# A change to a kernel

A Trainium2 kernel in Tile for eight cores. Each change is traced through the code before it is run; then its result is given, and at the end why.

## The inputs

From the reference program:

~~~python
D_MODEL = 1024
BATCH = 1
SEQ = 1024
DEPTH = 1
D_PLE = 256
RET_HEAD_DIM = 128
RET_WIDTH = D_MODEL // 2
RET_HEADS = RET_WIDTH // RET_HEAD_DIM
RET_CHUNK = 128
RWKV_HEAD_DIM = 64
RWKV_WIDTH = D_MODEL - RET_WIDTH
RWKV_HEADS = RWKV_WIDTH // RWKV_HEAD_DIM
DECAY_LORA = 64
AAA_LORA = 64
GATE_LORA = 128
D_FF = ((8 * D_MODEL + 3 * 256 - 1) // (3 * 256)) * 256
RET_COLS = 4 * RET_WIDTH
RWKV_COLS = 3 * RWKV_WIDTH + DECAY_LORA + AAA_LORA + GATE_LORA
IN_COLS = RET_COLS + RWKV_COLS
NORM_EPS = 1e-6
RET_GN_EPS = 1e-5
RWKV_GN_EPS = 64e-5
kernel_name = "hybrid_retention_rwkv7_parallel_heads"
_first_inputs = setup_float32
_narrow_inputs = setup_float32
~~~

The reference program's inputs, by name, type and shape, before any split over the cores:

~~~text
x: bfloat16 [1, 1024, 1024]
p: bfloat16 [1, 1, 1024, 256]
norm_mix_w: bfloat16 [1, 1024]
w_in: bfloat16 [1, 1024, 3840]
ret_norm_w: bfloat16 [1, 512]
rw_mu: bfloat16 [1, 1792]
rw_w0: bfloat16 [1, 512]
rw_w2: bfloat16 [1, 64, 512]
rw_a0: bfloat16 [1, 512]
rw_a2: bfloat16 [1, 64, 512]
rw_g2: bfloat16 [1, 128, 512]
rw_k_k: bfloat16 [1, 512]
rw_k_a: bfloat16 [1, 512]
rw_r_k: bfloat16 [1, 8, 64]
rw_ln_w: bfloat16 [1, 512]
rw_ln_b: bfloat16 [1, 512]
w_o: bfloat16 [1, 1024, 1024]
norm_ffn_w: bfloat16 [1, 1024]
w_gate: bfloat16 [1, 1024, 2816]
w_up: bfloat16 [1, 1024, 2816]
w_down: bfloat16 [1, 2816, 1024]
norm_ple_w: bfloat16 [1, 1024]
w_ple_gate: bfloat16 [1, 1024, 1024]
w_ple_up: bfloat16 [1, 256, 1024]
final_norm_w: bfloat16 [1024]
~~~

## The kernel

This version passes the check below. Parts that the changes do not touch are left out, as marked.

~~~python
from contextlib import ExitStack
import numpy as np
import ml_dtypes
import concourse.bass as bass
from concourse import mybir
from concourse.libnrt import PhysicalAddress
from concourse.replica_groups import get_dma_mask_from_physical, logical_to_physical_core_id
BF = mybir.dt.bfloat16
F32 = mybir.dt.float32
ALU = mybir.AluOpType
ACT = mybir.ActivationFunctionType
ALL8 = ("core_a", "core_b", "hbm")
GROUPS = [list(range(8))]
LC = 0.5 * float(np.exp(-0.5))
def input_shard_spec():
    return {
        "x": (None, ALL8, None),
        "p": (None, None, ALL8, None),
        "rw_w0": (None, ALL8),
        "rw_a0": (None, ALL8),
        "rw_k_k": (None, ALL8),
        "rw_k_a": (None, ALL8),
# ... lines 23 to 31 left out
    ident = np.eye(128, dtype=np.float32)
# ... lines 33 to 43 left out
    idc = np.concatenate([ident[:64, :64], ident[:64, :64]], axis=0)
# ... lines 45 to 60 left out
def kernel(tc, ins, outs):
    nc = tc.nc
    out = outs[0]
    V, S, G, PE, SP = nc.vector, nc.scalar, nc.gpsimd, nc.tensor, nc.sync
# ... lines 65 to 70 left out
    def mm(o, l, r, start=True, stop=True, skip=False):
        return PE.matmul(o, lhsT=l, rhs=r, start=start, stop=stop, skip_group_check=skip)
    chain = []
    def wdma(o, i, window=2):
        ins_ = SP.dma_start(out=o, in_=i)
        if len(chain) >= window:
            tc.add_manual_dep(
                ins_.ins,
                chain[-window].ins.name,
                mybir.DependencyInfo(mybir.DependencyClass.Sync, mybir.DependencyReason.DATA),
                reason="prefetch window",
            )
        chain.append(ins_)
        return ins_
    wpool = tc.sbuf_pool(name="weights", bufs=1, side="right")
    pool = tc.sbuf_pool(name="keep", bufs=1)
    with wpool as wp, pool as kp, ExitStack() as wu_stack, tc.psum_pool(name="ps1", bufs=1) as pp:
        wg = wp.tile([128, 8, 2816], BF, name="wg")
        wo = wp.tile([128, 8, 1024], BF, name="wo")
        pack = kp.tile([128, 898], BF, name="pack")
        xo = kp.tile([128, 1024], BF, name="xo")
        nmr = kp.tile([8, 128], BF, name="nmr")
        vr = kp.tile([19, 128], BF, name="vr")
        va = kp.tile([6, 128], BF, name="va")
        vecf = kp.tile([128, 40], F32, name="vecf")
        mixT = [kp.tile([128, 4, 128], BF, name=f"mixT{h}") for h in range(2)]
        up = kp.tile([128, 1024], BF, name="up")
        gsb = kp.tile([128, 512], BF, name="gsb")
        ones = kp.tile([128, 128], BF, name="ones")
        mhalf = kp.tile([128, 8], F32, name="mhalf")
        eps = kp.tile([128, 4], F32, name="eps")
        fnw = kp.tile([128, 1024], BF, name="fnw")
        ident = pack[:, 0:128]
# ... lines 104 to 110 left out
        idc = pack[:, 834:898]
# ... lines 112 to 115 left out
        with tc.sbuf_pool(name="p1", bufs=1) as p1, ExitStack() as pm_stack:
            pm = pm_stack.enter_context(tc.sbuf_pool(name="pm", bufs=1, side="right"))
            w5 = pm.tile([128, 8, 128], BF, name="w5")
            w4 = pm.tile([128, 8, 128], BF, name="w4")
            w3 = pm.tile([128, 8, 128], BF, name="w3")
            wq = pm.tile([128, 8, 128], BF, name="wq")
            wk = pm.tile([128, 8, 128], BF, name="wk")
            w5g = p1.tile([128, 8, 128], BF, name="w5g")
            wgate = p1.tile([128, 8, 512], BF, name="wgate")
            trig = pm.tile([128, 1024], BF, name="trig")
            rmask = p1.tile([128, 128], BF, name="rmask")
            rcol = p1.tile([128, 3], F32, name="rcol")
            wa2 = p1.tile([128, 64], BF, name="wa2")
            g2 = p1.tile([128, 512], BF, name="g2")
            po = p1.tile([128, 256], BF, name="po")
            wpu = p1.tile([128, 2, 1024], BF, name="wpu")
            lnw = p1.tile([128, 64], BF, name="lnw")
            lnb = p1.tile([128, 64], BF, name="lnb")
            rnw = p1.tile([128, 512], BF, name="rnw")
# ... lines 135 to 143 left out
            sq0 = pm.tile([128, 1024], BF, name="sq0", tag="e2", bufs=4)
            st = p1.tile([128, 8], F32, name="st")
            S.activation(sq0[:], xo[:], ACT.Square, accum_out=st[:, 0:1])
            def late(o, i):
                S.dma_start(out=o, in_=i)
            def twice(n):
                return vr[n : n + 1, :].rearrange("o (h f) -> o h f", h=2)
            def dup(v):
                return v.unsqueeze(1).broadcast_to([1, 2, 64])
            SP.dma_start(out=w5[:], in_=win[:, :, 3584:3712])
            SP.dma_start(out=w4[:, :, 0:64], in_=win[:, :, bass.ds(2048 + pid * 64, 64)])
# ... lines 155 to 168 left out
            late(twice(2), dup(ins["rw_r_k"][0, 0:1, :]))
            wdma(w3[:, :, 64:128], win[:, :, bass.ds(3072 + pid * 64, 64)], 1)
            wdma(w3[:, :, 0:64], win[:, :, bass.ds(1024 + pid * 64, 64)])
            wdma(wk[:], win[:, :, bass.ds(512 + (pid // 2) * 128, 128)])
            wdma(wgate[:, 6:8], win[:, 6:8, 1536:2048])
# ... lines 174 to 193 left out
            def wload(dst, src, kn=4, window=2, lo=0, hi=2816):
                for f0 in range(lo, hi, 512):
                    fn = min(512, 2816 - f0)
                    for k in range(0, 8, kn):
                        wdma(dst[:, k : k + kn, f0 : f0 + fn], src[:, k : k + kn, f0 : f0 + fn], window)
            wload(wg, wgr, 4, 3)
            if True:
                def bank(n, b, dt=F32, w=512):
                    return pp.tile([128, w], dt, name=n, tag=f"b{b}", bufs=1)
                class Two:
                    def __init__(self, n, b):
                        self.t = [bank(f"{n}_{h}", b + h) for h in range(2)]
                    def __getitem__(self, idx):
                        p, f = idx
                        h = f.start // 512
                        return self.t[h][p, f.start - 512 * h : f.stop - 512 * h]
                ALLP = slice(0, 128)
                xnA = pm.tile([128, 9, 8, 128], BF, name="xnA")
                V.memset(xnA[:, 0, :, 127:128], 0.0)
                lrA = pm.tile([128, 9, 128], BF, name="lrA")
                V.memset(lrA[:, 0, 127:128], 0.0)
                V.tensor_scalar(st[:, 1:2], st[:, 0:1], 1.0 / 1024, 1e-6, op0=ALU.mult, op1=ALU.add)
                G.tensor_tensor(st[:, 2:3], st[:, 1:2], mhalf[:, 0:1], op=ALU.pow)
                xn = pm.tile([128, 1024], BF, name="xn", tag="e2", bufs=4)
                V.tensor_scalar(xn[:], xo[:], st[:, 2:3], None, op0=ALU.mult)
                pnm = bank("pnm", 1, BF, 40)
                PE.transpose(pnm[:, 0:8], nmr[:], ident[0:8, 0:8])
                V.tensor_copy(vecf[:, 16:24], pnm[:, 0:8])
                pt = bank("ptx", 0, BF, 1024)
                for k in range(8):
                    PE.transpose(pt[:, k * 128 : (k + 1) * 128], xn[:, k * 128 : (k + 1) * 128], ident)
                xnO = p1.tile([128, 8, 128], BF, name="xnO")
                lrO = p1.tile([128, 128], BF, name="lrO")
                plr = bank("plr", 2, F32, 128)
                for z in range(2):
                    K = slice(4 * z, 4 * z + 4)
                    V.tensor_tensor(
                        xnO[:, K],
                        pt[:, 512 * z : 512 * z + 512].rearrange("p (k t) -> p k t", k=4),
                        vecf[:, 16 + 4 * z : 20 + 4 * z].unsqueeze(2).broadcast_to([128, 4, 128]),
                        op=ALU.mult,
                    )
# ... lines 236 to 245 left out
                gw = p1.tile([128, 512], BF, name="gw")
                gth = p1.tile([128, 512], BF, name="gth", tag="s_kn", bufs=1)
# ... lines 248 to 250 left out
                gsum = p1.tile([128, 512], BF, name="gsum")
                S.copy(gsum[:], psg[:])
                pva = bank("pva", 3, BF, 40)
                PE.transpose(pva[:, 0:6], va[:], ident[0:6, 0:6])
                om = p1.tile([128, 10], F32, name="om")
                V.tensor_scalar(om[:, 1:3], pva[:, 0:2], -1.0, 1.0, op0=ALU.mult, op1=ALU.add)
                V.tensor_copy(vecf[:, 1:3], pva[:, 0:2])
                V.tensor_scalar(om[:, 4:6], pva[:, 2:4], 0.5, None, op0=ALU.mult)
                V.tensor_scalar(om[:, 0:1], pva[:, 4:5], -1.0, 1.0, op0=ALU.mult, op1=ALU.add)
                V.tensor_copy(vecf[:, 0:1], pva[:, 4:5])
                V.tensor_scalar(om[:, 6:7], pva[:, 5:6], -1.0, None, op0=ALU.mult)
                V.tensor_scalar(om[:, 9:10], pva[:, 5:6], 0.5, None, op0=ALU.mult)
                rkw = p1.tile([128, 2], BF, name="rkw")
                dg = [p1.tile([128, 128], BF, name=f"dg{i}") for i in range(2)]
                def columns():
                    V.tensor_copy(vecf[:, 3:4], pvr[:, 0:1])
                    V.tensor_copy(vecf[:, 7:9], pvr[:, 1:3])
                    V.tensor_scalar(om[:, 3:4], vecf[:, 3:4], -1.0, 1.0, op0=ALU.mult, op1=ALU.add)
                    V.tensor_scalar(om[:, 7:8], vecf[:, 7:8], 0.5, None, op0=ALU.mult)
                    V.tensor_scalar(om[:, 8:9], vecf[:, 7:8], -0.5, 1.0, op0=ALU.mult, op1=ALU.add)
                    V.tensor_scalar(rkw[:], half, vecf[:, 8:9], None, op0=ALU.mult)
                    V.memset(om[0:64, 3:4], 1.0)
                    V.memset(vecf[0:64, 3:4], 0.0)
                prevc = p1.tile([128, 8], BF, name="prevc")
                queue = []
                def fil(n):
                    for _ in range(min(n, len(queue))):
                        queue.pop(0)()
                def proj_one(dst, w, h, k):
                    mm(
                        dst[:].rearrange("p (r t) -> p r t", r=4),
                        w[:, k, 0:128],
                        xnA[:, 1 + 4 * h : 5 + 4 * h, k, :],
                        start=(k == 0),
                        stop=(k == 7),
                    )
                def proj(dst, w, h, ks=range(8)):
                    for k in ks:
                        proj_one(dst, w, h, k)
                def wt(n):
                    return p1.tile([128, 512], BF, name=n, tag="s_" + n, bufs=1)
                def c64(n, tag, bufs=2):
                    return p1.tile([128, 8, 64], BF, name=n, tag=tag, bufs=bufs)
                def flat(t):
                    return t[:].rearrange("p c t -> p (c t)")
                def f32(n):
                    return p1.tile([128, 512], F32, name=n, tag="f", bufs=5)
                def s1(n):
                    return p1.tile([128, 512], BF, name=n, tag="s_" + n, bufs=1)
                t5 = pm.tile([128, 1024], BF, name="t5", tag="e2", bufs=4)
                h5 = pm.tile([128, 1024], BF, name="h5", tag="e2", bufs=4)
                vraw = pm.tile([128, 1026], BF, name="vraw")
                sq, at, am, bt, m_, kt, rt, rkk = (wt(n) for n in ("sq", "at", "am", "bt", "m_", "kt", "rt", "rkk"))
                XT12 = c64("XT12", "XT12", 1)
                k2 = m_
                ta, Gp, Gi, Gf = (s1(n) for n in ("ta", "Gp", "Gi", "Gf"))
                r_ = p1.tile([128, 512], BF, name="r_")
                k_ = p1.tile([128, 512], BF, name="k_")
                vtok = p1.tile([128, 8, 128], BF, name="vtok")
                Wa = p1.tile([128, 8, 128], BF, name="Wa")
                dgg = [p1.tile([128, 128], BF, name=f"dgg{i}") for i in range(2)]
                gdb = p1.tile([128, 128], BF, name="gdb")
                n2 = p1.tile([128, 2, 4], F32, name="n2")
                M2 = p1.tile([128, 8, 64], BF, name="M2")
                onesf = p1.tile([128, 1], F32, name="onesf")
                V.memset(onesf[:], 1.0)
                V.memset(vraw[:, 0:2], 0.0)
                rot = {}
                psqk = {}
                raw = {}
                def q_proj(nm, w, b, k):
                    if k == 0:
                        psqk[nm] = bank("ps" + nm, b)
                    mm(
                        psqk[nm][:].rearrange("p (r t) -> p r t", r=4),
                        w[:, k, 0:128],
                        xnA[:, bass.ds(1 + 4 * (pid % 2), 4), k, :],
                        start=(k == 0),
                        stop=(k == 7),
                    )
                    if k == 7:
                        raw[nm] = pm.tile([128, 512], BF, name="raw" + nm)
                        S.copy(raw[nm][:], psqk[nm][:])
                def products(nm, E):
                    rc = pm.tile([128, 512], BF, name="rc" + nm)
                    rs2 = pm.tile([128, 512], BF, name="rs" + nm)
                    E.tensor_tensor(rc[:], raw[nm][:], trig[:, 0:512], op=ALU.mult)
                    E.tensor_tensor(rs2[:], raw[nm][:], trig[:, 512:1024], op=ALU.mult)
                    rot[nm] = (rc, rs2)
                mine = p1.tile([128, 2, 512], BF, name="mine")
                rr = p1.tile([128, 2, 2, 512], BF, name="rr")
                def rope(n, nm, sc, b):
                    rc, rs2 = rot[nm]
                    pr = bank("pr" + nm, b)
                    mm(pr[:], ident, rc[:], stop=False)
                    mm(pr[:], rotm, rs2[:], start=False)
                    if n:
                        S.activation(mine[:, n, :], pr[:], ACT.Copy, scale=sc)
                    else:
                        V.tensor_scalar(mine[:, n, :], pr[:], sc, None, op0=ALU.mult)
                def chunk(n, c):
                    return rr[:, c // 4, n, (c % 4) * 128 : (c % 4) * 128 + 128]
# ... lines 353 to 370 left out
                def v_tok(g):
                    pv = bank(f"pv{g}", 6 + g)
                    for c in range(4 * g, 4 * g + 4):
                        O = slice((c % 4) * 128, (c % 4) * 128 + 128)
                        mm(pv[:, O], vraw[:, 2 + c * 128 : 130 + c * 128], dg[0][:], stop=False)
                        mm(pv[:, O], vraw[:, 1 + c * 128 : 129 + c * 128], dg[1][:], start=False)
                    S.copy(vtok[:, 4 * g : 4 * g + 4, :].rearrange("p c t -> p (c t)"), pv[:])
                def gd_gate():
                    psd = bank("psd", 0, F32, 132)
                    for k in range(8):
                        mm(psd[:, 1:129], w5g[:, k, :], xnO[:, k, :], start=(k == 0), stop=(k == 7))
                    for k in range(8):
                        mm(psd[:, 0:1], w5g[:, k, :], prevc[:, k : k + 1], start=(k == 0), stop=(k == 7))
                    gdc = p1.tile([128, 130], BF, name="gdc")
                    S.copy(gdc[:, 0:129], psd[:, 0:129])
                    return gdc
                def gd_finish(gdc):
                    psd2 = bank("psd2", 7, F32, 128)
                    mm(psd2[:], dgg[0][:], gdc[:, 1:129], stop=False)
                    mm(psd2[:], dgg[1][:], gdc[:, 0:128], start=False)
                    S.activation(gdb[:], psd2[:], ACT.Tanh, scale=0.5)
                mats = {}
                held = {}
                def masked_mm(nm, lh, rh, g, b):
                    if nm not in mats:
                        mats[nm] = p1.tile([128, 8, 128], BF, name=nm + "T", tag="m_" + nm, bufs=1)
                    psm = held[nm, g] = bank(f"psm{nm}{g}", b)
                    for c in range(4 * g, 4 * g + 4):
                        H, t0 = where(c)
                        T = slice(t0, t0 + 128)
                        mm(psm[:, (c % 4) * 128 : (c % 4) * 128 + 128], lh[H, T], rh[H, T])
                def masked_op(nm, mask, g, split=False):
                    dst, psm = mats[nm], held[nm, g]
                    G4 = slice(4 * g, 4 * g + 4)
                    mb = mask.unsqueeze(1).broadcast_to([128, 4, 128])
                    if split:
                        S.copy(dst[:, G4].rearrange("p c t -> p (c t)"), psm[:])
                        G.tensor_tensor(dst[:, G4], dst[:, G4], mb, op=ALU.mult)
                    else:
                        V.tensor_tensor(dst[:, G4], psm[:].rearrange("p (c t) -> p c t", c=4), mb, op=ALU.mult)
                def masked(nm, lh, rh, mask, g, b):
                    masked_mm(nm, lh, rh, g, b)
                    masked_op(nm, mask, g)
                def low_block(X21):
                    p21 = bank("p21", 0, BF)
                    for c in range(8):
                        PE.transpose(p21[0:64, c * 64 : c * 64 + 64], X21[P2, c, :], ident[P2, P2])
                    S.copy(XT12[0:64].rearrange("p c t -> p (c t)"), p21[0:64, :])
                def w_keys():
                    pta = bank("pta", 5, BF)
                    for j in range(4):
                        PE.transpose(pta[:, j * 128 : (j + 1) * 128], at[:, j * 128 : (j + 1) * 128], ident)
                    V.tensor_tensor(
                        Wa[:, :, 0:64].rearrange("p (g j) f -> p g j f", g=2),
                        pta[:].rearrange("p (j g f) -> p g j f", j=4, g=2),
                        n2[:].unsqueeze(3).broadcast_to([128, 2, 4, 64]),
                        op=ALU.mult,
                    )
                def w_values():
                    psq = bank("psq0", 5)
                    for c in range(8):
                        mm(psq[:, c * 64 : (c + 1) * 64], mats["ak"][:, c, :], vtok[:, c, 64:128])
                    for g in range(2):
                        G4 = slice(4 * g, 4 * g + 4)
                        V.tensor_tensor(Wa[:, G4, 64:128], psq[:, 256 * g : 256 * g + 256].rearrange("p (c f) -> p c f", c=4), n2b[:, G4], op=ALU.mult)
                def tokens(nm, src, b):
                    ptt = bank("pt" + nm, b, BF)
                    for j in range(4):
                        PE.transpose(ptt[:, j * 128 : (j + 1) * 128], src[:, j * 128 : (j + 1) * 128], ident)
                    mats[nm] = ptt
                def tokens_keep(nm):
                    tk = p1.tile([128, 4, 128], BF, name=nm)
                    S.copy(tk[:].rearrange("p j f -> p (j f)"), mats[nm][:])
                    mats[nm] = tk
                def where(c):
                    g, j = divmod(c, 4)
                    return slice(64 * g, 64 * g + 64), j * 128
                def block_mm(dst, lh, rh, start=True):
                    for c in range(8):
                        for b in range(2):
                            B = slice(64 * b, 64 * b + 64)
                            mm(dst[B, c * 64 : c * 64 + 64], lh[B, c, :], rh[B, c, :], start=start, skip=not start)
# ... lines 453 to 455 left out
                def shift5(h):
                    C = slice(h * 512, (h + 1) * 512)
                    if h == 0:
                        V.tensor_scalar(t5[:, C], lrf[:, 128 + 512 * h : 640 + 512 * h], om[:, 1:2], None, op0=ALU.mult)
                    V.tensor_scalar(h5[:, C], lrf[:, 127 + 512 * h : 639 + 512 * h], vecf[:, 1:2], None, op0=ALU.mult)
                    V.tensor_tensor(h5[:, C], h5[:, C], t5[:, C], op=ALU.add)
                    S.activation(h5[0:64, C], h5[0:64, C], ACT.Tanh)
                def scale4(s, h):
                    P, H = slice(64 * s, 64 * s + 64), slice(64 * h, 64 * h + 64)
                    S.activation(t4[s][H, :], ps4[h][P, :], ACT.Copy, scale=om[P, 0:1])
                def shift4(s, h):
                    P, H = slice(64 * s, 64 * s + 64), slice(64 * h, 64 * h + 64)
                    hh = (r_, k_)[s]
                    if h == 0:
                        V.tensor_copy(hh[H, 0:1], t4[s][H, 0:1])
                    else:
                        V.scalar_tensor_tensor(hh[H, 0:1], ps4[0][P, 511:512], vecf[P, 0:1], t4[s][H, 0:1], op0=ALU.mult, op1=ALU.add)
                    V.scalar_tensor_tensor(hh[H, 1:512], ps4[h][P, 0:511], vecf[P, 0:1], t4[s][H, 1:512], op0=ALU.mult, op1=ALU.add)
                def lora(h):
                    H = slice(64 * h, 64 * h + 64)
                    mm(psz[H, :], wa2[0:64, :], h5[0:64, h * 512 : (h + 1) * 512])
                    mm(psa[H, :], wa2[64:128, :], h5[64:128, h * 512 : (h + 1) * 512])
                S.activation(t5[:, 512:1024], lrf[:, 640:1152], ACT.Copy, scale=om[:, 1:2])
                shift5(0)
                shift5(1)
                psz = bank("psz", 4)
                psa = bank("psa", 5)
                for h in range(2):
                    proj(ps4[h], w4, h, range(4))
                lora(0)
                lora(1)
                for h in range(2):
                    proj(ps4[h], w4, h, range(4, 8))
                thz = f32("thz")
                S.activation(thz[:], psz[:], ACT.Tanh, scale=0.5, bias=om[:, 4:5])
                S.activation(ta[:], psa[:], ACT.Tanh, scale=0.5, bias=om[:, 5:6])
                S.activation(Gp[:], thz[:], ACT.Exp, scale=LC, bias=eps[:, 3:4])
                G.tensor_scalar(Gp[:], Gp[:], om[:, 6:7], None, op0=ALU.mult)
                G.tensor_scalar(am[:], ta[:], om[:, 9:10], om[:, 9:10], op0=ALU.mult, op1=ALU.add)
                gcum, gc = f32("gcum"), f32("gc")
                gv = gcum[:].rearrange("p (j t) -> p j t", j=4)
                cmid = p1.tile([128, 5], F32, name="cmid")
                V.tensor_tensor_scan(gcum[:], thz[:], onesf[:].broadcast_to([128, 512]), 0.0, op0=ALU.add, op1=ALU.add)
                V.tensor_copy(cmid[:, 0:4].unsqueeze(2), gv[:, :, 63:64])
                V.tensor_tensor(gc[:].rearrange("p (j t) -> p j t", j=4), gv, cmid[:, 0:4].unsqueeze(2).broadcast_to([128, 4, 128]), op=ALU.subtract)
                scale4(1, 0)
                shift4(1, 0)
                scale4(1, 1)
                S.activation(Gi[:], gc[:], ACT.Exp, scale=LC)
                G.tensor_tensor(am[:], am[:], Gi[:], op=ALU.mult)
                shift4(1, 1)
                S.activation(Gf[:], gc[:], ACT.Exp, scale=-LC)
                S.activation(sq[:], k_[:], ACT.Square, scale=om[:, 6:7])
                V.tensor_tensor(Gp[:], Gp[:], Gf[:], op=ALU.mult)
                V.tensor_tensor(at[:], k_[:], Gp[:], op=ALU.mult)
                V.tensor_tensor(bt[:], k_[:], am[:], op=ALU.mult)
                scale4(0, 0)
                scale4(0, 1)
                ps3 = [bank(f"ps3{h}", 6 + h) for h in range(2)]
                proj(ps3[0], w3, 0)
                pvr = bank("pvr", 0, BF, 40)
                PE.transpose(pvr[:, 0:3], vr[0:3, :], ident[0:3, 0:3])
                columns()
                G.tensor_scalar(m_[:], ta[:], om[:, 7:8], om[:, 8:9], op0=ALU.mult, op1=ALU.add)
                proj(ps3[1], w3, 1)
                G.tensor_tensor(k2[:], k_[:], m_[:], op=ALU.mult)
                G.tensor_tensor(kt[:], k2[:], Gi[:], op=ALU.mult)
                G.tensor_scalar(dgg[0][:], ident, om[:, 2:3], None, op0=ALU.mult)
                G.tensor_scalar(dgg[1][:], ident, vecf[:, 2:3], None, op0=ALU.mult)
                G.tensor_copy(XT12[64:128], idc[64:128].unsqueeze(1).broadcast_to([64, 8, 64]))
                k_items = [lambda k=k: q_proj("k", wk, 0, k) for h in range(1) for k in range(8)]
                q_items = [lambda k=k: q_proj("q", wq, 1, k) for h in range(1) for k in range(8)]
                queue += k_items + q_items
                pn = bank("pn", 0, F32, 16)
                for j in range(4):
                    mm(pn[:, 2 * j : 2 * j + 2], sq[:, j * 128 : (j + 1) * 128], half)
                V.tensor_scalar(n2[:], pn[:, 0:8].rearrange("p (j h) -> p h j", h=2), 1e-24, None, op0=ALU.max)
                V.reciprocal(n2[:], n2[:])
                n2c = n2[:].rearrange("p h j -> p (h j)")
                n2b = n2c.unsqueeze(2).broadcast_to([128, 8, 64])
                V.tensor_tensor(M2[:], gtc.unsqueeze(1).broadcast_to([128, 8, 64]), n2b, op=ALU.mult)
                P2 = slice(64, 128)
                X = c64("x0", "X")
                psx = [bank(f"psx{g}", 4 + g) for g in range(2)]
                for g in range(2):
                    for c in range(4 * g, 4 * g + 4):
                        H, t0 = where(c)
                        for b in range(2):
                            T = slice(t0 + 64 * b, t0 + 64 * b + 64)
                            mm(psx[g][64 * b : 64 * b + 64, (c % 4) * 64 : (c % 4) * 64 + 64], at[H, T], bt[H, T])
                for g in range(2):
                    G4 = slice(4 * g, 4 * g + 4)
                    V.tensor_tensor(X[:, G4], psx[g][:, 0:256].rearrange("p (c t) -> p c t", c=4), M2[:, G4], op=ALU.mult)
                for h in range(2):
                    S.copy(vraw[:, 2 + h * 512 : 514 + h * 512], ps3[h][:])
                fil(6)
                pxt = bank("pxt", 5, BF)
                for c in range(8):
                    for b in range(2):
                        B = slice(64 * b, 64 * b + 64)
                        PE.transpose(pxt[B, c * 64 : c * 64 + 64], X[B, c, :], ident[B, B])
                XT = c64("xt0", "XT")
                S.copy(flat(XT), pxt[:])
                shift4(0, 0)
                shift4(0, 1)
                TT = c64("tt0", "TT")
                V.tensor_tensor(TT[:], XT[:], idc.unsqueeze(1).broadcast_to([128, 8, 64]), op=ALU.add)
                V.tensor_scalar(dg[0][:], ident, om[:, 3:4], None, op0=ALU.mult)
                V.tensor_scalar(dg[1][:], ident, vecf[:, 3:4], None, op0=ALU.mult)
                fil(3)
                psX, psXT = bank("psX", 2), bank("psXT", 3)
                psT = bank("psT", 4)
                for lev in range(1, 6):
                    block_mm(psX, XT, X)
                    Xn = c64(f"x{lev}", "X")
                    V.tensor_copy(flat(Xn), psX[:])
                    if lev < 5:
                        block_mm(psXT, X, XT)
                        XTn = c64(f"xt{lev}", "XT")
                        S.copy(flat(XTn), psXT[:])
                        XT = XTn
                    if lev == 1:
                        mm(psT[:], ident, flat(TT), skip=True)
                    else:
                        block_mm(psT, X, TT, start=False)
                        TT = c64(f"tt{lev - 1}", "TT")
                        S.copy(flat(TT), psT[:])
                    X = Xn
                    if lev == 1:
                        w_keys()
                        fil(2)
                        products("k", G)
                        G.tensor_tensor(rt[:], r_[:], Gf[:], op=ALU.mult)
                        G.tensor_tensor(rkk[:], r_[:], k2[:], op=ALU.mult)
                    elif lev == 2:
                        masked("ak", kt, at, lt, 0, 6)
                    elif lev == 3:
                        masked("ak", kt, at, lt, 1, 7)
                        v_tok(0)
                        X21 = c64("X21", "X21", 1)
                        ps21 = [bank(f"ps21{g}", (0, 5)[g], F32, 256) for g in range(2)]
                        for c in range(8):
                            H, t0 = where(c)
                            mm(ps21[c // 4][P2, (c % 4) * 64 : (c % 4) * 64 + 64], at[H, t0 + 64 : t0 + 128], bt[H, t0 : t0 + 64])
                    elif lev == 4:
                        v_tok(1)
                        for g in range(2):
                            G4 = slice(4 * g, 4 * g + 4)
                            V.tensor_tensor(X21[P2, G4], ps21[g][P2, :].rearrange("p (c t) -> p c t", c=4), n2b[P2, G4], op=ALU.mult)
                    else:
                        low_block(X21)
                        V.tensor_copy(prevc[:].unsqueeze(1), xnA[:, bass.ds(pid, 1), :, 127])
                        w_values()
                        rope(0, "k", 128.0**-0.5, 6)
                block_mm(psT, X, TT, start=False)
                TT = c64("tt5", "TT")
                S.copy(flat(TT), psT[:])
                pn2 = bank("pn2", 7, F32, 16)
                for j in range(4):
                    mm(pn2[:, 2 * j : 2 * j + 2], rkk[:, j * 128 : (j + 1) * 128], rkw[:])
                swap_halves(0)
                fil(2)
                bv = p1.tile([128, 8, 64], BF, name="bv", tag="s_ta", bufs=1)
                sb = p1.tile([128, 2, 4], F32, name="sb")
                V.tensor_copy(sb[:], pn2[:, 0:8].rearrange("p (j h) -> p h j", h=2))
                G.tensor_tensor(bv[:], vtok[:, :, 64:128], sb[:].rearrange("p h j -> p (h j)").unsqueeze(2).broadcast_to([128, 8, 64]), op=ALU.mult)
                G.tensor_tensor(bv[:], bv[:], lnb[:].unsqueeze(1).broadcast_to([128, 8, 64]), op=ALU.add)
                wu_box = []
                yra = p1.tile([128, 8, 64], BF, name="yra")
                yr = p1.tile([128, 8, 64], BF, name="yr", tag="s_Gi", bufs=1)
                rktok = p1.tile([128, 8, 128], BF, name="rktok")
                Rf = p1.tile([128, 8, 64], F32, name="Rf", tag="f", bufs=5)
                Rb = p1.tile([128, 8, 64], BF, name="Rb", tag="s_Gp", bufs=1)
                sm = p1.tile([128, 8, 128], BF, name="sm")
                def ret_tokens(b):
                    pk = bank("pk", b, BF, 1024)
                    for c in range(8):
                        PE.transpose(pk[:, c * 128 : (c + 1) * 128], chunk(0, c), ident)
                    mats["pk"] = pk
                def ret_update():
                    psU = bank("psU", 4)
                    for c in range(7):
                        mm(psU[:, c * 64 : (c + 1) * 64], rktok[:, c, :], vtok[:, c, 0:64])
                    return psU
                def ret_state(c):
                    if c == 0:
                        V.tensor_copy(Rf[:, 1, :], psU[:, 0:64])
                    else:
                        V.scalar_tensor_tensor(Rf[:, c + 1, :], Rf[:, c, :], rcol[:, 2:3], psU[:, c * 64 : (c + 1) * 64], op0=ALU.mult, op1=ALU.add)
                def ret_scores(g):
                    pss[g] = bank(f"pss{g}", g)
                    for j in range(4):
                        mm(pss[g][:, j * 128 : (j + 1) * 128], chunk(0, 4 * g + j), chunk(1, 4 * g + j))
                def ret_mask(g):
                    G4 = slice(4 * g, 4 * g + 4)
                    mb = rmask[:].unsqueeze(1).broadcast_to([128, 4, 128])
                    V.tensor_tensor(sm[:, G4], sm[:, G4], mb, op=ALU.mult)
                pss = {}
                def ret_out():
                    psR = bank("psR", 0)
                    for c in range(8):
                        O = slice(c * 64, (c + 1) * 64)
                        mm(psR[:, O], sm[:, c, :], vtok[:, c, 0:64], stop=(c == 0))
                        if c > 0:
                            mm(psR[:, O], chunk(1, c), Rb[:, c, :], start=False)
                    S.activation(flat(yr), psR[:], ACT.Copy, scale=rcol[:, 1:2])
                pT = p1.tile([128, 256], BF, name="pT")
                def rwkv_gate():
                    psg2 = bank("psg2", 1)
                    mm(psg2[:], gdb[:], g2[:], stop=False)
                    mm(psg2[:], ones[:], g2[:], start=False)
                    mats["g"] = psg2
                def ple_in():
                    ptp = bank("ptp", 7, BF, 256)
                    for k in range(2):
                        PE.transpose(ptp[:, k * 128 : (k + 1) * 128], po[:, k * 128 : (k + 1) * 128], ident)
                    S.copy(pT[:], ptp[:])
                def ple_up(h):
                    psu = bank(f"psu{h}", (7, 2)[h])
                    for k in range(2):
                        mm(psu[:], pT[:, k * 128 : (k + 1) * 128], wpu[:, k, h * 512 : (h + 1) * 512], start=(k == 0), stop=(k == 1))
                    mats["u", h] = psu
                def ple_keep(h):
                    S.activation(up[:, h * 512 : h * 512 + 512], mats["u", h][:], ACT.Copy, scale=0.5)
                W = Wa
                R2 = p1.tile([128, 8, 128], BF, name="R2", tag="m_ak", bufs=1)
                L1, L2 = slice(0, 64), slice(64, 128)
                pw = Two("pw", 2)
                def split_copy(dst, src, P):
                    V.tensor_copy(dst[P, 0:4, :].rearrange("p c f -> p (c f)"), src[P, 0:512])
                    S.copy(dst[P, 4:8, :].rearrange("p c f -> p (c f)"), src[P, 512:1024])
                for c in range(8):
                    mm(pw[L1, c * 128 : (c + 1) * 128], TT[L1, c, :], W[L1, c, :])
                split_copy(W, pw, L1)
                ph = p1.tile([64, 12], F32, name="ph")
                V.tensor_tensor(ph[0:64, 0:3], cmid[0:64, 1:4], cmid[0:64, 0:3], op=ALU.subtract)
                V.tensor_tensor(ph[0:64, 8:9], gcum[0:64, 511:512], cmid[0:64, 3:4], op=ALU.subtract)
                V.tensor_copy(ph[0:64, 9:10], cmid[64:128, 0:1])
                V.tensor_tensor(ph[0:64, 3:4], ph[0:64, 8:9], ph[0:64, 9:10], op=ALU.add)
                V.tensor_tensor(ph[0:64, 4:7], cmid[64:128, 1:4], cmid[64:128, 0:3], op=ALU.subtract)
                S.activation(ph[0:64, 0:7], ph[0:64, 0:7], ACT.Exp, scale=-LC)
                tokens("bk", bt, 0)
                fil(1)
                pw2 = Two("pw2", 4)
                for c in range(8):
                    mm(pw2[L2, c * 128 : (c + 1) * 128], XT12[:, c, :], W[:, c, :])
                split_copy(R2, pw2, L2)
                tokens_keep("bk")
                tokens("kk", kt, 7)
                fil(1)
                for c in range(8):
                    mm(pw[L2, c * 128 : (c + 1) * 128], TT[L2, c, :], R2[L2, c, :])
                split_copy(W, pw, L2)
                tokens_keep("kk")
                masked_mm("rb", bt, rt, 0, 6)
                masked_op("rb", le, 0)
                btok, ktok = mats["bk"], mats["kk"]
                fil(1)
                HT = p1.tile([64, 8, 128], BF, name="HT")
                MT = p1.tile([64, 8, 64], BF, name="MT", tag="s_Gf", bufs=1)
                mv = p1.tile([128, 8, 2], F32, name="mv")
                ysb = p1.tile([128, 8, 64], BF, name="ysb", tag="s_am", bufs=1)
                rs = p1.tile([128, 8], F32, name="rs")
                nb = p1.tile([128, 8], F32, name="nb")
# ... lines 720 to 727 left out
                def ys(c):
                    return psY[c // 4][:, (c % 4) * 64 : (c % 4) * 64 + 64]
                for c in range(8):
                    g, j = divmod(c, 4)
                    O = slice(c * 64, (c + 1) * 64)
# ... lines 733 to 736 left out
                def h_out(g):
                    psH[g] = bank(f"psH{g}", (6, 1)[g])
                    mm(psH[g][0:64, :], sel1 if g else sel0, rt[:], skip=True)
                    for c in range(4 * g, 4 * g + 4):
                        mm(psH[g][0:64, (c % 4) * 128 : (c % 4) * 128 + 128], W[:, c, 0:64], rbT[:, c, :], start=False, skip=True)
                    S.copy(HT[:, 4 * g : 4 * g + 4, :].rearrange("p j t -> p (j t)"), psH[g][0:64, :])
                def stats(cs, between=None):
                    bs = {}
                    for c in cs:
                        bs[c] = p1.tile([128, 6], F32, name=f"bs{c}", tag="bs", bufs=4)
                        V.bn_stats(bs[c][:], ys(c))
                        if between:
                            between(c)
                    for c in cs:
                        V.bn_aggr(mv[:, c, :], bs[c][:])
                def scales(g):
                    Q = slice(4 * g, 4 * g + 4)
                    V.tensor_scalar(nb[:, Q], mv[:, Q, 1], 64e-5, None, op0=ALU.add)
                    G.tensor_tensor(rs[:, Q], nb[:, Q], mhalf[:, 0:4], op=ALU.pow)
                ymid = p1.tile([128, 4, 64], F32, name="ymid")
                def normalise(cs):
                    Q = slice(cs[0], cs[-1] + 1)
                    V.scalar_tensor_tensor(nb[:, Q], mv[:, Q, 0], -1.0, rs[:, Q], op0=ALU.mult, op1=ALU.mult)
                    yield
                    for c in cs:
                        S.activation(ysb[:, c, :], ys(c), ACT.Identity, scale=rs[:, c : c + 1], bias=nb[:, c : c + 1])
                def affine(Q):
                    n = Q.stop - Q.start
                    V.tensor_tensor(ysb[:, Q], ysb[:, Q], lnw[:].unsqueeze(1).broadcast_to([128, n, 64]), op=ALU.mult)
                    V.tensor_tensor(ysb[:, Q], ysb[:, Q], bv[:, Q], op=ALU.add)
                px = []
                def pxs(f):
                    return px[f // 4][:, (f % 4) * 128 : (f % 4) * 128 + 128]
                def resid(fs):
                    for f in fs:
                        if f % 4 == 0:
                            px.append(bank(f"px{f // 4}", 6 + f // 4))
                        mm(pxs(f), xo[:, f * 128 : (f + 1) * 128], ident, start=(f % 4 == 0), skip=True)
                def centre(c):
                    V.scalar_tensor_tensor(ymid[:, c - 4, :], ys(c), mv[:, c, 0:1], lnw[:], op0=ALU.subtract, op1=ALU.mult)
                def rescale(c):
                    V.scalar_tensor_tensor(ysb[:, c, :], ymid[:, c - 4, :], rs[:, c : c + 1], bv[:, c, :], op0=ALU.mult, op1=ALU.add)
                states = {}
                def step(c):
                    O = slice(c * 64, (c + 1) * 64)
                    Sc = p1.tile([64, 64], BF, name=f"S{c}", tag="Sc", bufs=7)
                    V.tensor_scalar(Sc[:], psS[0:64, (c - 1) * 64 : c * 64], ph[0:64, c - 1 : c], None, op0=ALU.mult)
                    if c < 7:
                        mm(psS[0:64, O], MT[:, c, :], Sc[:], start=False, skip=True)
                    states[c] = Sc
                def y_own(c):
                    mm(ys(c), rbT[:, c, :], W[:, c, 64:128], start=(c % 4 == 0), skip=True)
                    mm(ys(c), mats["rk"][:, c, :], vtok[:, c, 64:128], start=False, skip=True)
                def y_state(c):
                    mm(ys(c), HT[:, c, :], states[c][:], start=False, skip=True)
                S.activation(st[:, 7:8], mhalf[:, 0:1], ACT.Silu)
                gdc = gd_gate()
                fil(8)
                step(1)
                ret_tokens(4)
# ... lines 797 to 804 left out
                psU = ret_update()
                masked_mm("rb", bt, rt, 1, 5)
                step(5)
                ret_state(0)
                ret_state(1)
                masked_mm("rk", kt, rt, 1, 3)
                masked_op("rk", le, 1, True)
                step(6)
# ... lines 813 to 815 left out
                ple_keep(0)
                masked_mm("rk", kt, rt, 0, 0)
                step(7)
                ret_state(3)
# ... lines 820 to 824 left out
                ret_state(6)
                S.copy(Rb[:, 1:8, :], Rf[:, 1:8, :])
                pm_stack.close()
                wup = wu_stack.enter_context(tc.sbuf_pool(name="wupool", bufs=1, side="right", reuse_waits="tile"))
                wu = wup.tile([128, 8, 2816], BF, name="wu")
# ... lines 830 to 846 left out
                for g in range(2):
                    S.copy(sm[:, 4 * g : 4 * g + 4].rearrange("p c t -> p (c t)"), pss[g][:])
                gd_finish(gdc)
                rwkv_gate()
# ... lines 851 to 865 left out
                pvn = bank("pvn", 0, BF, 40)
                PE.transpose(pvn[:, 0:19], vr[:], ident[0:19, 0:19])
                mm(psgl[:], ident, gsum[:], start=False)
                S.activation(gth[:], psgl[:], ACT.Silu)
                S.activation(st[:, 6:7], mhalf[:, 0:1], ACT.Sqrt, scale=-1.0)
# ... lines 871 to 875 left out
                yw = p1.tile([128, 8, 64], BF, name="yw", tag="s_m_", bufs=1)
# ... lines 877 to 882 left out
                mr = p1.tile([128, 512], BF, name="mr", tag="s_kt", bufs=1)
                mvr = p1.tile([128, 4, 2], F32, name="mvr")
                br = [p1.tile([128, 6], F32, name=f"br{n}", tag="br", bufs=4) for n in range(4)]
                mw = p1.tile([128, 512], BF, name="mw", tag="s_bt", bufs=1)
# ... lines 887 to 889 left out
                for n in range(4):
                    PE.transpose(pmw[:, n * 128 : (n + 1) * 128], mw[:, n * 128 : (n + 1) * 128], ident)
                S.copy(mixT[1][:].rearrange("p n t -> p (n t)"), pmw[:])
                for n in range(4):
                    V.bn_stats(br[n][:], yv[:, n, :])
                for n in range(4):
                    V.bn_aggr(mvr[:, n, :], br[n][:])
                rsr = p1.tile([128, 4], F32, name="rsr")
                S.activation(rsr[:], mvr[:, :, 1], ACT.Sqrt, bias=eps[:, 2:3])
                mc = p1.tile([128, 2, 128], F32, name="mc", tag="f", bufs=5)
# ... lines 900 to 903 left out
                for n in (2, 3):
                    V.tensor_scalar(mr[:, n * 128 : (n + 1) * 128], yv[:, n, :], mvr[:, n, 0:1], rsr[:, n : n + 1], op0=ALU.subtract, op1=ALU.mult)
                S.copy(vecf[:, 24:40], pvn[:, 3:19])
                ple_keep(1)
                V.tensor_scalar(mr[:, 128:256], mc[:, 1], rsr[:, 1:2], None, op0=ALU.mult)
                V.tensor_tensor(mr[:, 256:512], mr[:, 256:512], gw[:, 256:512], op=ALU.mult)
                def w_out(ks, halves=(0, 1)):
                    for h in halves:
                        for k in ks:
                            for f in range(4 * h, 4 * h + 4):
                                mm(pxs(f), wo[:, k, f * 128 : (f + 1) * 128], mixT[k // 4][:, k % 4, :], start=False, skip=True)
                w_out(range(4, 7))
                pmr = bank("pmr", 5, BF)
                for n in range(4):
                    PE.transpose(pmr[:, n * 128 : (n + 1) * 128], mr[:, n * 128 : (n + 1) * 128], ident)
                V.tensor_copy(mixT[0][:].rearrange("p n t -> p (n t)"), pmr[:])
                w_out(range(7, 8))
                w_out(range(4), (0,))
                manual.close()
        with tc.sbuf_pool(name="p2", bufs=1, reuse_waits="tile") as p2:
            wdn = [p2.tile([128, 2, 1024], BF, name=f"wdn{k}") for k in range(11)]
            wpg = p2.tile([128, 8, 1024], BF, name="wpg")
            wdr = ins["w_down"][0].rearrange("(k p) f -> p k f", p=128)
            def dload(ks):
                for k in ks:
                    wdma(wdn[k][:], wdr[:, 2 * k : 2 * k + 2], 4)
# ... lines 930 to 942 left out
            def norm_scaled(name, c0):
                t = p2.tile([128, 8, 128], BF, name=name)
                s = p2.tile([128, 8, 128], BF, name=name + "sq", tag="sq", bufs=1)
                for b in range(2):
                    B = slice(4 * b, 4 * b + 4)
                    V.tensor_tensor(t[:, B, :], px[b][:].rearrange("p (f t) -> p f t", f=4), vecf[:, c0 + 4 * b : c0 + 4 * b + 4].unsqueeze(2).broadcast_to([128, 4, 128]), op=ALU.mult)
                    S.activation(s[:, B, :].rearrange("p f t -> p (f t)"), px[b][:], ACT.Square)
                return t, s
            xf, sf = norm_scaled("xf", 24)
            sA = p2.tile([128, 4, 128], F32, name="sA", tag="tg", bufs=2)
            sB = p2.tile([128, 128], BF, name="sB")
            V.tensor_tensor(sA[:], sf[:, 0:4], sf[:, 4:8], op=ALU.add)
            V.tensor_tensor(sA[:, 0:2], sA[:, 0:2], sA[:, 2:4], op=ALU.add)
            V.tensor_tensor(sB[:], sA[:, 0], sA[:, 1], op=ALU.add)
            rF = p2.tile([128, 128], F32, name="rF")
            hT = [p2.tile([128, 4, 128], BF, name=f"hT{i}") for i in range(6)]
            def down(k, fs=range(8)):
                for f in fs:
                    mm(pxs(f), wdn[k // 2][:, k % 2, f * 128 : (f + 1) * 128], hT[k // 4][:, k % 4, :], start=False, skip=True)
            prev = []
            for f0 in range(0, 22, 4):
# ... lines 964 to 981 left out
                tg = p2.tile([128, 4, 128], F32, name=f"tg{f0}", tag="tg", bufs=2)
                sg = p2.tile([128, 4, 128], BF, name=f"sg{f0}", tag="sg", bufs=2)
                tu = p2.tile([128, 4, 128], BF, name=f"tu{f0}", tag="tu", bufs=2)
# ... lines 985 to 996 left out
            x2b = p2.tile([128, 8, 128], BF, name="x2b")
# ... lines 998 to 1000 left out
            rr2 = p2.tile([128, 4], F32, name="rr2")
            x2u = [p2.tile([128, 512], F32, name=f"x2u{h}", tag="tg", bufs=2) for h in range(2)]
            s3 = p2.tile([128, 6], F32, name="s3")
            cols = ((0, 512, 0), (512, 384, 1), (896, 128, 3))
            pgp = [bank(f"pgp{c0}", b, F32, n) for c0, n, b in cols]
            def gate(z, ks):
                c0, n, _ = cols[z]
                for k in ks:
                    mm(pgp[z][:], xp[:, k, :], wpg[:, k, c0 : c0 + n], start=(k == 0), stop=(k == 7))
# ... lines 1010 to 1025 left out
            ths = [p2.tile([128, n], BF, name=f"th{z}") for z, (_, n, _) in enumerate(cols)]
            xcol = [xps[c0 // 512][:, c0 % 512 : c0 % 512 + n] for c0, n, _ in cols]
            def sigm(z):
                S.activation(ths[z][:], pgp[z][:], ACT.Tanh, scale=rr2[:, 2:3])
            def add(z):
                c0, n, _ = cols[z]
                V.tensor_tensor(ths[z][:], ths[z][:], up[:, c0 : c0 + n], op=ALU.mult)
                mm(xcol[z], ident, ths[z][:], start=False, skip=True)
            def square(z):
                S.activation(ths[z][:], xcol[z], ACT.Square, scale=1.0 / 32, accum_out=s3[:, z : z + 1])
# ... lines 1036 to 1046 left out
            yo = p2.tile([128, 1024], BF, name="yo")
# ... lines 1048 to 1076 left out
~~~

## The check

Each version is built for the chip and then run in the instruction-level simulator with its race detector on. The run must end, and the outputs must be finite and agree with the reference within bounds. A version can fail by a data race, a semaphore race, a deadlock, NaN or inf, wrong values, a read of memory that it has not written, or a refusal by the build. The simulator fills memory that was never written with NaN and refuses most reads of bytes that still belong to an earlier tile. Tile gives a tile its slot at its first write; tiles of one tag take their slots in the order in which the code first writes them, while other ready work may be reordered; a deadlock over slots is found when the kernel is built.

## Change 1, to the kernel above

~~~diff
--- before.py
+++ after.py
@@ -490,7 +490,6 @@
                 S.activation(thz[:], psz[:], ACT.Tanh, scale=0.5, bias=om[:, 4:5])
                 S.activation(ta[:], psa[:], ACT.Tanh, scale=0.5, bias=om[:, 5:6])
                 S.activation(Gp[:], thz[:], ACT.Exp, scale=LC, bias=eps[:, 3:4])
-                G.tensor_scalar(Gp[:], Gp[:], om[:, 6:7], None, op0=ALU.mult)
                 G.tensor_scalar(am[:], ta[:], om[:, 9:10], om[:, 9:10], op0=ALU.mult, op1=ALU.add)
                 gcum, gc = f32("gcum"), f32("gc")
                 gv = gcum[:].rearrange("p (j t) -> p j t", j=4)
@@ -506,33 +505,27 @@
                 shift4(1, 1)
                 S.activation(Gf[:], gc[:], ACT.Exp, scale=-LC)
                 S.activation(sq[:], k_[:], ACT.Square, scale=om[:, 6:7])
-                V.tensor_tensor(Gp[:], Gp[:], Gf[:], op=ALU.mult)
+                V.scalar_tensor_tensor(Gp[:], Gp[:], om[:, 6:7], Gf[:], op0=ALU.mult, op1=ALU.mult)
                 V.tensor_tensor(at[:], k_[:], Gp[:], op=ALU.mult)
-                V.tensor_tensor(bt[:], k_[:], am[:], op=ALU.mult)
                 scale4(0, 0)
                 scale4(0, 1)
                 ps3 = [bank(f"ps3{h}", 6 + h) for h in range(2)]
                 proj(ps3[0], w3, 0)
                 pvr = bank("pvr", 0, BF, 40)
                 PE.transpose(pvr[:, 0:3], vr[0:3, :], ident[0:3, 0:3])
-                columns()
-                G.tensor_scalar(m_[:], ta[:], om[:, 7:8], om[:, 8:9], op0=ALU.mult, op1=ALU.add)
-                proj(ps3[1], w3, 1)
-                G.tensor_tensor(k2[:], k_[:], m_[:], op=ALU.mult)
-                G.tensor_tensor(kt[:], k2[:], Gi[:], op=ALU.mult)
-                G.tensor_scalar(dgg[0][:], ident, om[:, 2:3], None, op0=ALU.mult)
-                G.tensor_scalar(dgg[1][:], ident, vecf[:, 2:3], None, op0=ALU.mult)
-                G.tensor_copy(XT12[64:128], idc[64:128].unsqueeze(1).broadcast_to([64, 8, 64]))
+                proj(ps3[1], w3, 1, range(4))
                 k_items = [lambda k=k: q_proj("k", wk, 0, k) for h in range(1) for k in range(8)]
                 q_items = [lambda k=k: q_proj("q", wq, 1, k) for h in range(1) for k in range(8)]
                 queue += k_items + q_items
                 pn = bank("pn", 0, F32, 16)
                 for j in range(4):
                     mm(pn[:, 2 * j : 2 * j + 2], sq[:, j * 128 : (j + 1) * 128], half)
+                proj(ps3[1], w3, 1, range(4, 5))
                 V.tensor_scalar(n2[:], pn[:, 0:8].rearrange("p (j h) -> p h j", h=2), 1e-24, None, op0=ALU.max)
                 V.reciprocal(n2[:], n2[:])
                 n2c = n2[:].rearrange("p h j -> p (h j)")
                 n2b = n2c.unsqueeze(2).broadcast_to([128, 8, 64])
+                V.tensor_tensor(bt[:], k_[:], am[:], op=ALU.mult)
                 V.tensor_tensor(M2[:], gtc.unsqueeze(1).broadcast_to([128, 8, 64]), n2b, op=ALU.mult)
                 P2 = slice(64, 128)
                 X = c64("x0", "X")
@@ -546,9 +539,16 @@
                 for g in range(2):
                     G4 = slice(4 * g, 4 * g + 4)
                     V.tensor_tensor(X[:, G4], psx[g][:, 0:256].rearrange("p (c t) -> p c t", c=4), M2[:, G4], op=ALU.mult)
-                for h in range(2):
-                    S.copy(vraw[:, 2 + h * 512 : 514 + h * 512], ps3[h][:])
-                fil(6)
+                proj(ps3[1], w3, 1, range(5, 8))
+                columns()
+                G.tensor_scalar(m_[:], ta[:], om[:, 7:8], om[:, 8:9], op0=ALU.mult, op1=ALU.add)
+                G.tensor_tensor(k2[:], k_[:], m_[:], op=ALU.mult)
+                G.tensor_tensor(kt[:], k2[:], Gi[:], op=ALU.mult)
+                G.tensor_scalar(dgg[0][:], ident, om[:, 2:3], None, op0=ALU.mult)
+                G.tensor_scalar(dgg[1][:], ident, vecf[:, 2:3], None, op0=ALU.mult)
+                G.tensor_copy(XT12[64:128], idc[64:128].unsqueeze(1).broadcast_to([64, 8, 64]))
+                S.copy(vraw[:, 2:514], ps3[0][:])
+                fil(3)
                 pxt = bank("pxt", 5, BF)
                 for c in range(8):
                     for b in range(2):
@@ -556,6 +556,7 @@
                         PE.transpose(pxt[B, c * 64 : c * 64 + 64], X[B, c, :], ident[B, B])
                 XT = c64("xt0", "XT")
                 S.copy(flat(XT), pxt[:])
+                S.copy(vraw[:, 514:1026], ps3[1][:])
                 shift4(0, 0)
                 shift4(0, 1)
                 TT = c64("tt0", "TT")
@@ -589,9 +590,11 @@
                         G.tensor_tensor(rkk[:], r_[:], k2[:], op=ALU.mult)
                     elif lev == 2:
                         masked("ak", kt, at, lt, 0, 6)
+                        fil(1)
                     elif lev == 3:
                         masked("ak", kt, at, lt, 1, 7)
                         v_tok(0)
+                        fil(1)
                         X21 = c64("X21", "X21", 1)
                         ps21 = [bank(f"ps21{g}", (0, 5)[g], F32, 256) for g in range(2)]
                         for c in range(8):
@@ -599,6 +602,7 @@
                             mm(ps21[c // 4][P2, (c % 4) * 64 : (c % 4) * 64 + 64], at[H, t0 + 64 : t0 + 128], bt[H, t0 : t0 + 64])
                     elif lev == 4:
                         v_tok(1)
+                        fil(1)
                         for g in range(2):
                             G4 = slice(4 * g, 4 * g + 4)
                             V.tensor_tensor(X21[P2, G4], ps21[g][P2, :].rearrange("p (c t) -> p c t", c=4), n2b[P2, G4], op=ALU.mult)
~~~

### Trace

**Step 1. The hunks.**
1. `G.tensor_scalar(Gp[:], Gp[:], om[:, 6:7], ...)` goes. Touches `Gp` (tag `s_Gp`).
2. `V.tensor_tensor(Gp, Gp, Gf)` becomes a `scalar_tensor_tensor` with `om[:, 6:7]`. `bt` moves below `n2b`. `columns()`, `m_`, `k2`, `kt`, `dgg` and the `XT12` upper half leave their place. `proj(ps3[1], w3, 1)` is split into k 0..3, 4 and 5..7 (bank 7), with the `pn` matmuls (bank 0) and the `psx` matmuls (banks 4, 5) between the parts.
3. After `X`, the last part of `proj`, `columns()` and the gpsimd work are placed. Only `vraw[:, 2:514]` is copied there, and `fil(6)` becomes `fil(3)`.
4. `vraw[:, 514:1026]` is copied after `XT`.
5. Levels 2, 3 and 4 each gain a `fil(1)`.

**Step 2. The fused `Gp`.** Before: Gp·om6, rounded to bf16, then ·Gf. Now: (Gp·om6)·Gf in one instruction, with op0 and op1 both mult. The product is the same with one rounding fewer. `Gp` and `Gf` are [128, 512] bf16 SBUF tiles starting at partition 0, so both inputs start in the same quadrant. The scalar is a [128, 1] fp32 column, and the Trainium skill's vector-engine page says a [P, 1] operand is read at its own dtype. The output lies exactly on in0. Does another reader want the scaled `Gp` before this line? The lines between `ACT.Exp` into `Gp` and the fused line name `am`, `gcum`, `gc`, `Gi`, `Gf`, `sq`, `k_`; none reads `Gp`. `om[:, 6:7]` comes from `pva` much earlier. `at` follows the fused line. Closed.

**Step 3. `bt` moved.** Its inputs `k_` (both `shift4(1, h)`) and `am` (after the product with `Gi`) are complete earlier. Its first reader is `mm(psx[g]..., at[H, T], bt[H, T])`, which comes after `P2`, `X` and `psx`, hence after the new place. `ysb`, which reuses `s_am`, and `mw`, which reuses `s_bt`, come far later.

**Step 4. Bank 0: `pvr` against `pn`.** Tag `b0` has one slot. In order: `PE.transpose(pvr[:, 0:3], ...)`, then the first `pn` matmul, and only after `X` does `columns()` read `pvr` with `V.tensor_copy(vecf[:, 3:4], pvr[:, 0:1])` and `V.tensor_copy(vecf[:, 7:9], pvr[:, 1:3])`. Previously both reads stood before `pn`. Now `pn` needs the slot that these two reads free, while code order on the vector engine puts `V.tensor_scalar(n2[:], pn...)`, the reciprocal, `M2` and `X` ahead of them. Executed strictly in code order, the vector engine would wait for `pn`, `pn` for the slot, and the slot for the vector engine.

Is that a real cycle? The edges are: `pn` matmul → release of `pvr` → the two copies → the `pvr` transpose → `vr` and `ident`. The copies also write `vecf`, which has earlier accesses. The latest ones printed before them are the scalar operands `vecf[P, 0:1]` in `shift4(1, 0)` and `shift4(1, 1)`, which precede `pn` in the code and do not use it. Between `pn` and `columns()`, the lines for `n2`, `bt`, `M2`, `psx`, `X` and `proj` name no `vecf`. So no data edge leads from the copies back to `pn`.

If the vector order is not fixed by the code, ready work may be moved ahead of work that is not ready. `n2` is not ready while `pn` has no slot, and the two copies are ready once the transpose is done. They run, `pvr` is released, `pn` is written, and `n2` follows. The first-write order of the tag is fixed, and it is `pvr`, `pn`, `psk`, which this schedule keeps. The suspicion of a slot deadlock closes on the lack of a dependency path, with some risk left in how far the scheduler looks ahead.

**Step 5. Late `columns()` and its consumers.** It writes `om[:, 3:4]`, `om[:, 7:9]`, `vecf[:, 3:4]`, `vecf[:, 7:9]` and `rkw`. Readers: `m_` uses `om[:, 7:8]` and `om[:, 8:9]` on the line after; `dg[0]` and `dg[1]` come after `TT`; `rkw` is used at `pn2`. All follow. `k2` is `m_` itself, and the order `m_`, `k2`, `kt` is retained. `kt` is first read in `masked("ak", ...)` at level 2; `k2` is read by the `kt` line and by `rkk` at level 1. `XT12[64:128]` is needed by `pw2`, after the levels; `low_block` fills the other half. `ta` is read by `m_` before `bv` takes `s_ta`.

**Step 6. Split `proj` in bank 7.** k = 0 has start true, k = 7 has stop true, and the parts 0..3, 4 and 5..7 cover each k once. Could an interleaved group clear the partial sum? `pn` starts in bank 0 and `psx` in banks 4 and 5. The Trainium skill's PSUM page confines what a first matmul clears to its own 2 KiB bank on the quadrants written. Bank 7 holds only `ps3[1]` until its copy. Closed.

**Step 7. `vraw`.** The first copy fills columns 2..513, the second 514..1025; columns 0 and 1 were set by memset. `v_tok(0)` at level 3 reads for c = 0 columns 2..129 and 1..128, for c = 3 columns 386..513 and 385..512. `v_tok(1)` for c = 7 reads up to 1025. Both copies precede level 3. Bank 6 is next used by `psmak0` at level 2 and bank 7 by `psmak1` at level 3, after the copies that free them.

**Step 8. Queue counts.** Before: 6, 3, 2 give 11 by level 1. Now: 3 after `X` (k items 0..2), 3 after `dg` (3..5), 2 at level 1 (6, 7). The eighth item sets `raw["k"]`, and `products("k", G)` comes right after that `fil(2)`, so the name exists. Levels 2, 3, 4 then take q items 0, 1, 2, giving 11 again. Later `fil(2)` and three `fil(1)` make 16, as before.

Bank 0 order is `psk`, then `ps210` at level 3, with the `psk` copy at level 1. Bank 1 takes `psq` at level 2 instead of just before the levels; no printed line between the two places takes bank 1. `v_tok` uses banks 6 and 7, so a q matmul beside it shares no bank.

**Step 9. Remaining banks.** `pxt` (bank 5) follows the `X` reads of `psx[1]`. `shift4(0, h)` still precedes `psX` and `psXT`; the definition of `ps4` is left out, and its order relative to them is unaltered. `swap_halves` is partly left out; its call keeps its place and its input from `rope` at level 5.

**Step 10. Weighing.** The values agree, every producer precedes its readers, and the queue reaches `raw["k"]` in time by an exact count of 3 + 3 + 2 = 8. The riskiest access is the read of `pvr` placed after `pn` claims the single slot of bank 0. It closes because `V.tensor_copy(vecf[:, 3:4], pvr[:, 0:1])` and its companion depend on nothing made from `pn` and, if the vector order is not fixed by the code, can be scheduled while `n2` waits. The forecast is a pass, with a build-time slot deadlock as the main alternative.

Verdict before the run: it passes the check (chance of passing: 77 in 100).

### Result

The version deadlocked.

~~~text
concourse.bass_interp.DeadlockException: Deadlock detected!
Tile pn_383 (needed by I-384, InstMatmult from kernel.py::72) is waiting for a slot of tag 'b0' of pool 'ps1' (bufs=1); all of that tag's slots are held by pvr_377.
If the tiles on a line above must be live at the same time, raise bufs= for their tag or give some of them another tag.
Core 0, ins I-385, InstMatmult from kernel.py::72 deadlocked waiting for instruction I-384, InstMatmult from kernel.py::72 to start in instruction I-385
Core 0, ins I-386, InstMatmult from kernel.py::72 deadlocked waiting for instruction I-385, InstMatmult from kernel.py::72 to start in instruction I-386
Core 0, ins I-389, InstTensorScalarPtr from kernel.py::524 deadlocked waiting for instruction I-385, InstMatmult from kernel.py::72 to complete in instruction I-389
Core 0, ins I-389, InstTensorScalarPtr from kernel.py::524 deadlocked waiting for instruction I-387, InstMatmult from kernel.py::72 to complete in instruction I-389
Core 0, ins I-389, InstTensorScalarPtr from kernel.py::524 deadlocked waiting for instruction I-384, InstMatmult from concourse/kern
~~~

## Trying a fix

Step 4 names this cycle, but its escape by reordering fails: `pn_383`, needed by I-384, waits for `b0` from `pvr_377`; I-389 is `n2`, ahead of `columns()`. The message is cut. Moving `pn` to bank 4, free after `thz` and before `psx[0]`, breaks the cycle and keeps `columns()` late.

~~~diff
--- before.py
+++ after.py
@@ -518,5 +518,5 @@
                 q_items = [lambda k=k: q_proj("q", wq, 1, k) for h in range(1) for k in range(8)]
                 queue += k_items + q_items
-                pn = bank("pn", 0, F32, 16)
+                pn = bank("pn", 4, F32, 16)
                 for j in range(4):
                     mm(pn[:, 2 * j : 2 * j + 2], sq[:, j * 128 : (j + 1) * 128], half)
~~~

Bank 4 now takes `psz`, `pn`, `psx[0]`. `thz` reads `psz` earlier, and `n2` reads `pn` without waiting for `columns()`; `psx[0]` then waits only for that read. Bank 0 takes `pvr`, then `psk`, whose first write follows `columns()`. Even in strict code order no printed wait leads back. The queue count of eight before `products` is unchanged. What remains is a second fault hidden by the build stop, such as one in the left-out users of bank 1. Chance of passing: 88 in 100.

The patched version passed the check.

The run confirms that `pn` in bank 4 ends the slot cycle; the patched version was not run on a chip. The patch cures the fault for the check. The forecast's "waits only for that read" is false: `psx[0]` also needs `at` and `bt`. The patch adds a slot wait of `psx[0]` on `n2`'s read of `pn`; in code order `bt`, which `psx[0]` needs, already follows that read on the vector engine. `columns()` stays late. Placing the two `pvr` copies before `pn` would be another place to mend.

## Why change 1 failed

The deciding rule comes from the message and the code: with one slot, a tile's last read must be able to run before the next tile's first write. The passing kernel called `columns()` before `pn`, so both reads of `pvr` stood ahead of that write and of every vector instruction that waits for `pn`.

On a chip. The build stops while the instructions are being ordered, so no program exists and nothing reaches a chip.

The trace in hindsight. Step 4 reached the right place and then closed it wrongly with "They run, `pvr` is released, `pn` is written". It assumed that the two copies would be lifted over the vector work in front of them because no data edge ties them to `pn`. That other ready work may be reordered did not help here: the result shows that the build did not escape this way.

Before the run the code showed both reads of `pvr` behind six vector instructions: the `n2` maximum, the reciprocal, `bt`, `M2` and two for `X`. Step 10 repeated the error by resting the pass on it. The counts in step 8 hold: 3 + 3 + 2 gives the eight k items, and 11 items are taken by level 4 before and after. The patched version leaves both the late `columns()` and these counts as they are.

To carry over. When a change moves the reads of a tile later, list the tiles of its tag in order of first write and check that, with `bufs=1`, the last read of each can run without anything that waits for the next. In straight code (no `If`, loop or block), a last read that stands in the code before the first write of the next meets this, unless it needs work that waits for a slot of another tag; one that stands after it must neither need such work nor, where its engine's order is fixed (as by `tc.manual_schedule`), stand behind it on its engine. Where the engine's order is fixed, do not count on the scheduler to hoist a later read past work that is itself waiting for the slot.
